# A change to a kernel

A Trainium2 kernel in Tile. Each change is traced through the code before it is run; then its result is given, and at the end why.

## The inputs

From the reference program:

~~~python
D_MODEL = 1024
BATCH = 1
SEQ = 2048
DEPTH = 2
GRID_W = 64
CTX_LEN = 256
EPS = 1e-6
ROPE_THETA = 10000.0
Q_BLOCK = 128
A_HEADS = 8
A_NOPE = 64
A_ROPE = 32
A_V = 64
A_QK = A_NOPE + A_ROPE
KV_LORA = 256
Q_LORA = 768
A_WIDTH = A_HEADS * A_V
B_HEADS = 4
B_DK = 64
B_DV = 128
B_KW = B_HEADS * B_DK
B_WIDTH = B_HEADS * B_DV
GATE_RANK = 16
GATE_TAU = 16.0
CHUNK = 64
C_HEADS = 16
C_HD = 64
C_WIDTH = C_HEADS * C_HD
WIN_ROWS = 8
WIN_COLS = 16
EVEN_SPLITS = (Q_LORA, KV_LORA, A_ROPE, A_WIDTH, B_KW, B_KW, B_WIDTH, 2 * GATE_RANK, B_WIDTH)
EVEN_IN = sum(EVEN_SPLITS)
ODD_IN = 4 * C_WIDTH
N_EVEN = (DEPTH + 1) // 2
N_ODD = DEPTH // 2
kernel_name = "hybrid_mla_gla_natten_prefix_dit"
_drawn_inputs = setup_inputs
def setup_inputs(seed: int = 0) -> dict:
    key = jax.random.key(seed)
    ks = jax.random.split(key, 23)
    D = D_MODEL
    def normal(i, shape, s=1.0):
        return s * jax.random.normal(ks[i], shape, jnp.float32)
    def gain(i, shape):
        return 1.0 + normal(i, shape, 0.05)
    return {
        "x": normal(0, (BATCH, SEQ, D)),
        "c": normal(1, (BATCH, D)),
        "ctx": normal(2, (BATCH, CTX_LEN, D)),
        "c_ctx": normal(3, (D,)),
        "norm_g": gain(4, (DEPTH, D)),
        "ada_w": normal(5, (DEPTH, D, 3 * D), 0.5 * D ** -0.5),
        "ada_b": normal(6, (DEPTH, 3 * D), 0.02),
        "ev_w_in": normal(7, (N_EVEN, D, EVEN_IN), D ** -0.5),
        "ev_q_norm": gain(8, (N_EVEN, Q_LORA)),
        "ev_w_uq": normal(9, (N_EVEN, Q_LORA, A_HEADS * A_QK), Q_LORA ** -0.5),
        "ev_kv_norm": gain(10, (N_EVEN, KV_LORA)),
        "ev_w_ukv": normal(11, (N_EVEN, KV_LORA, A_HEADS * (A_NOPE + A_V)), KV_LORA ** -0.5),
        "ev_q_gain": gain(12, (N_EVEN, A_QK)),
        "ev_k_gain": gain(13, (N_EVEN, A_QK)),
        "ev_gate_w": normal(14, (N_EVEN, 2, GATE_RANK, B_KW), GATE_RANK ** -0.5),
        "ev_gate_b": normal(15, (N_EVEN, 2, B_KW), 0.1),
        "ev_gla_norm": gain(16, (N_EVEN, B_WIDTH)),
        "ev_w_out": normal(17, (N_EVEN, A_WIDTH + B_WIDTH, D), (A_WIDTH + B_WIDTH) ** -0.5),
        "od_w_in": normal(18, (N_ODD, D, ODD_IN), D ** -0.5),
        "od_q_gain": gain(19, (N_ODD, C_HD)),
        "od_k_gain": gain(20, (N_ODD, C_HD)),
        "od_rpb": normal(21, (N_ODD, C_HEADS, 2 * WIN_ROWS - 1, 2 * WIN_COLS - 1), 0.1),
        "od_w_out": normal(22, (N_ODD, C_WIDTH, D), C_WIDTH ** -0.5),
    }
def setup_inputs(seed=0):
    import zlib
    import numpy as np
    out = dict(_drawn_inputs(seed))
    spreads = {}
    factors = {'ctx': 3.381,
     'norm_g': 4.144,
     'ada_b': 3.806,
     'ev_q_norm': 8.0,
     'ev_w_uq': 6.519,
     'ev_kv_norm': 8.0,
     'ev_q_gain': 8.0,
     'ev_k_gain': 8.0,
     'ev_gate_b': 8.0,
     'ev_gla_norm': 7.983,
     'od_q_gain': 8.0,
     'od_k_gain': 8.0,
     'od_rpb': 8.0}
    for name, (base, spread) in spreads.items():
        noise = np.random.default_rng([zlib.crc32(name.encode()), seed]).standard_normal(out[name].shape)
        drawn = base * np.exp(spread * noise) if base else spread * noise
        out[name] = jnp.asarray(drawn.astype(out[name].dtype))
    for name, factor in factors.items():
        out[name] = (out[name] * factor).astype(out[name].dtype)
    return out
~~~

## The kernel

This version passes the check below. Parts that the changes do not touch are left out, as marked.

~~~python
import numpy as np
from contextlib import ExitStack
import concourse.bacc as _bacc
import concourse.bass as bass
import concourse.tile as tile
from concourse import mybir
from concourse.bass_utils import run_bass_kernel_spmd
from concourse.masks import make_identity
F32 = mybir.dt.float32
F32R = mybir.dt.float32r
AF = mybir.ActivationFunctionType
ALU = mybir.AluOpType
AX = mybir.AxisListType
PSUM = bass.MemoryType.PSUM
P = 128
D = 1024
KD = D // P
SEQ = 2048
CTX = 256
T = SEQ + CTX
NT = T // P
NCT = CTX // P
EPS = 1e-6
A_HEADS, A_NOPE, A_ROPE, A_V = 8, 64, 32, 64
A_QK = A_NOPE + A_ROPE
# ... lines 26 to 28 left out
A_SCALE = A_QK ** -0.5
AXES = ((32, 8, 8), (64, 16, 16))
# ... lines 31 to 36 left out
def win_start(ax, q):
    n, w, _ = AXES[ax]
# ... lines 39 to 55 left out
def pieces(kind, ax, g, a, n):
    blocks, u = BLOCKS[kind][ax], AXES[ax][2]
    out = []
    for p in range(n):
# ... lines 60 to 62 left out
        else:
            out.append([p, i, 1])
    return out
class Kern:
    def __init__(self, tc, nc, ins, scr):
        self.tc, self.nc, self.i, self.scr = tc, nc, ins, scr
        self.n = 0
        self.ahead, self.calls, self.chain, self.marks = [], 0, None, {}
    def pool(self, es, name, bufs=1, space=None, **kw):
        if space is None:
            return es.enter_context(self.tc.tile_pool(name=name, bufs=bufs, **kw))
        return es.enter_context(self.tc.tile_pool(name=name, bufs=bufs, space=space, **kw))
    def tl(self, pool, shape, tag, dt=F32, bufs=None):
        self.n += 1
        kw = {} if bufs is None else {"bufs": bufs}
        return pool.tile(shape, dt, tag=tag, name=f"{tag}_{self.n}", **kw)
    def act(self, out, in_, func=AF.Copy, **kw):
        return self.nc.scalar.activation(out, in_, func, **kw)
    def load(self, out, in_):
        with self.tc.issue_after(self.chain.ins) if self.chain else ExitStack():
            self.chain = self.nc.sync.dma_start(out, in_)
        return self.chain
    def mm3(self, out, lhs, rhs, ks, start=True, stop=True):
        lh, ll = lhs
        rh, rl = rhs
        n = len(ks)
        for j, k in enumerate(ks):
            self.nc.tensor.matmul(out, lh(k), rh(k), start=start and j == 0, stop=False)
            self.nc.tensor.matmul(out, lh(k), rl(k), start=False, stop=False)
            self.nc.tensor.matmul(out, ll(k), rh(k), start=False, stop=stop and j == n - 1)
    def mm3_steps(self, out, lhs, rhs, ks):
        lh, ll = lhs
        rh, rl = rhs
        n = len(ks)
        for j, k in enumerate(ks):
            self.nc.tensor.matmul(out, lh(k), rh(k), start=j == 0, stop=False)
            self.nc.tensor.matmul(out, lh(k), rl(k), start=False, stop=False)
            yield self.nc.tensor.matmul(out, ll(k), rh(k), start=False, stop=j == n - 1)
    def weave(self, main, side, ratio, lag, head=0):
        due, done, over = -float(head * ratio), [], 0.0
        while True:
            with ExitStack() as es:
                n = len(done) - lag - 1 + int(over)
                if n >= 0:
                    es.enter_context(self.tc.issue_after(done[min(n, len(done) - 1)].ins))
                if next(main, self) is self:
                    break
            self.pump()
            due += ratio
            while due >= 1:
                due -= 1
                r = next(side, None)
                if r is None:
                    over += 1
                else:
                    done.append(r)
        for _ in side:
            pass
    def pump(self):
        self.calls += 1
        while self.ahead and self.calls % 4 == 0:
            with ExitStack() as es:
                for x in self.marks.values():
                    es.enter_context(self.tc.issue_after(x.ins))
                r = next(self.ahead[0], self)
            if r is not self:
                break
            self.ahead.pop(0)
    def drain(self):
        while self.ahead:
            for _ in self.ahead.pop(0):
                pass
    @staticmethod
    def cells(tiles, js, keep=lambda t, j: True, edge=2):
        n = len(tiles)
        groups = [tiles[:edge]] + [[t] for t in tiles[edge : n - edge]] + [tiles[n - edge :]]
        return [(t, j) for g in groups for j in js for t in g if keep(t, j)]
    def pair_steps(self, ps, blk, w):
        hi, lo = self.ring
        wh, wl = w
        for n in range(2):
            c = slice((blk + n) * P, (blk + n) * P + P)
            o = ps[:, n * 256 : n * 256 + 256].rearrange("p (a t) -> p a t", a=2)
            for j, k in enumerate(range(KD)):
                self.nc.tensor.matmul(o, wh(k)[:, c], hi[:, :, k, :], start=j == 0, stop=False)
                self.nc.tensor.matmul(o, wh(k)[:, c], lo[:, :, k, :], start=False, stop=False)
# ... lines 149 to 161 stand in the diff
        for n, (t, j) in enumerate(cells):
            yield from cell(t, j)
            if last["j", j] == n and done:
                done(j)
            for x in of(t):
                i = tiles.index(x) + self.hbufs
                if last["t", x] == n and i < len(tiles):
                    del hT[x]
                    hT[tiles[i]] = prep(tiles[i])
    def rpow(self, out, in_, mul, add):
        g = self.nc.gpsimd
        g.tensor_scalar(out=out, in0=in_, scalar1=mul, scalar2=add, op0=ALU.mult, op1=ALU.add)
        shp = list(out.shape)
        self.power = g.tensor_tensor(out=out, in0=out, in1=self.mhalf[:, : shp[1]], op=ALU.pow)
    def consts(self, es):
        nc = self.nc
        self.cp = self.pool(es, "const")
        cp = self.cp
        self.ident = self.tl(cp, [P, P], "ident")
        make_identity(nc, self.ident[:])
        self.mtwos = self.tl(cp, [P, 64], "mtwos")
        nc.gpsimd.memset(self.mtwos[:], -2.0)
        self.mhalf = self.tl(cp, [P, 8], "mhalf")
        nc.gpsimd.memset(self.mhalf[:], -0.5)
        self.ng = self.tl(cp, [P, 2, KD], "ng")
        nc.sync.dma_start(self.ng[:], self.i["norm_g"])
        self.modA = [self.tl(cp, [P, KD, 2], f"modA{l}") for l in range(2)]
        self.modB = [self.tl(cp, [P, KD, 2], f"modB{l}") for l in range(2)]
        self.condT = self.tl(cp, [P, KD, 2], "condT")
        cond = self.tl(cp, [P, KD, 2], "cond")
        nc.sync.dma_start(cond[:], self.i["cond"])
        th = self.tl(cp, [P, KD, 2], "condth")
        self.act(th[:], cond[:], AF.Tanh, scale=0.5)
        nc.vector.scalar_tensor_tensor(out=th[:], in0=th[:], scalar=1.0, in1=cond[:], op0=ALU.add, op1=ALU.mult)
        nc.vector.tensor_scalar(out=self.condT[:], in0=th[:], scalar1=0.5, scalar2=None, op0=ALU.mult)
        self.pick = self.tl(cp, [P, 2, 2], "pick")
        nc.gpsimd.memset(self.pick[:], 0.0)
        for c in range(2):
            nc.gpsimd.memset(self.pick[:, c, c : c + 1], 1.0)
        self.gates = self.scr("gates", (2, 2, D), F32)
        self.H = self.scr("H", (2, NT, P, D), F32)
    def ada_first(self, sp, pp, tags):
        nc = self.nc
        bias = self.tl(sp, [P, 2, KD], "adabc", bufs=1)
        nc.sync.dma_start(bias[:], self.i["ada_bc"])
        wide = self.tl(sp, [P, KD, 64], "cond64", bufs=1)
        nc.gpsimd.memset(wide[:], 0.0)
        nc.vector.tensor_copy(wide[:, :, :2], self.condT[:])
        sel = self.tl(sp, [P, 2], "adasel", bufs=1)
        nc.vector.tensor_tensor(out=sel[:], in0=self.ident[:, :2], in1=self.ident[:, 64:66], op=ALU.add)
        for n, b in enumerate((0, 2, 1, 3)):
            ps = self.tl(pp, [P, 512], tags[0], bufs=2)
            for hf in range(2):
                w = self.tl(sp, [P, 4, 512], "adaw", bufs=8)
                nc.sync.dma_start(w[:], self.i["ada_w"][0, :, b, hf * 4 : hf * 4 + 4, :])
                for k in range(4):
                    r = slice((k % 2) * 64, (k % 2) * 64 + 64)
                    nc.tensor.matmul(ps[r, :], wide[:, hf * 4 + k, :], w[:, k, :], start=hf == 0 and k < 2, stop=hf == 1 and k > 1)
            row = self.tl(sp, [P, 512], "adarow", bufs=2)
            self.act(row[:], ps[:])
            pt = self.tl(pp, [P, 512], tags[1], bufs=2)
            p3 = pt[:, :8].rearrange("p (j c) -> p j c", j=4)
            for j in range(4):
                nc.tensor.matmul(p3[:, j, :], row[:, j * P : j * P + P], sel[:], start=True, stop=True)
            s = slice((b % 2) * 4, (b % 2) * 4 + 4)
            col = lambda v: v.unsqueeze(2).to_broadcast([P, 4, 2])
# ... lines 228 to 279 left out
    def prep(self, l, t, src, pp, tag):
        return self.modulate(l, t, *self.transposed(t, src, pp, tag))
    def transposed(self, t, src, pp, tag, xp=None):
# ... lines 283 to 290 left out
        ps = [self.tl(pp, [P, 4, P], tag[0], bufs=tag[1]) for _ in range(2)]
# ... lines 292 to 307 left out
    def reload(self, l, t):
        nc, sp = self.nc, self.prp
        x = self.tl(sp, [P, D], "x", bufs=1)
        nc.sync.dma_start(x[:], self.H[l, t])
        h = x[:].rearrange("p (k t) -> p k t", k=KD)
        hi, lo = self.slots(t)
        self.act(hi, h)
        nc.vector.tensor_tensor(out=lo, in0=h, in1=hi, op=ALU.subtract)
        return hi, lo
    def split_w(self, *a, **kw):
        d = {}
        for _ in self.split_steps(d, 0, *a, **kw):
            pass
        return d[0]
    def split_steps(self, dst, key, wp, src, K, cols, tag, step, rows=None, stage=None, place=None):
        nc = self.nc
        sp, bufs, width = stage or (self.prp, self.wbufs, cols)
        if place is None:
            place = [self.tl(wp, [P, K, cols], tag + z, F32R, bufs=1) for z in "hl"]
        hi, lo = dst[key] = place
        for k0 in range(0, K, step):
            s = slice(k0, min(k0 + step, K))
            for c0 in range(0, cols, width):
                c = slice(c0, c0 + width)
                w = self.tl(sp, [P, s.stop - k0, width], "wraw", bufs=bufs)
                self.wload = nc.sync.dma_start(w[:], src[:, s, c])
# ... lines 334 to 343 left out
    def even_latent(self, ws, wrest, kept):
        nc, tc = self.nc, self.tc
        self.QT = self.scr("QT", (A_HEADS, 2, A_QK + 1, T), F32)
        self.KT = self.scr("KT", (A_HEADS, 2, A_QK + 1, T), F32)
        self.Vn = self.scr("Vn", (P, NT, 512), F32)
        self.Un = self.scr("Un", (NT, P, 1568), F32)
        with ExitStack() as es:
            pp = self.pool(es, "epA", bufs=2, space=PSUM, reuse_waits="tile")
            px = ("px", 2)
            hT, lat, nat, win = {}, {}, {}, {}
            with ExitStack() as es2:
# ... lines 355 to 357 left out
                hT[0] = self.modulate(0, 0, *rows)
                hi, lo = win[0] = [self.tl(ws, [P, KD, LAT_CHUNK], "W0" + z, F32R, bufs=1) for z in "hl"]
# ... lines 360 to 366 left out
            wp = self.pool(es, "ewA", side="left", reuse_waits="tile")
            sp = self.pool(es, "esA", bufs=2, side="left", reuse_waits="tile")
            hT[1] = self.prep(0, 1, self.i["xin"], pp, px)
            for j in (1, 2):
                win[j] = self.split_w(ws, self.i["w_lat"][:, j], KD, LAT_CHUNK, f"W{j}", 2)
            behind = self.wload
            vec = self.tl(wp, [P, 8], "lnorm")
            nc.sync.dma_start(vec[:], self.i["lat_norm"])
            qkg = self.tl(wp, [P, 4], "qkg")
            nc.sync.dma_start(qkg[:], self.i["qk_gain_col"])
            gr = self.tl(wp, [P, 2, 32], "grow")
            nc.sync.dma_start(gr[:], self.i["qk_gain_row"].partition_broadcast(P))
            wuq = self.split_w(ws, self.i["w_uq"], 6, 768, "WU", 1, rows=vec[:, 0:6])
            wkv = self.split_w(wp, self.i["w_ukv"], 2, 1024, "wkv", 1, rows=vec[:, 6:8])
            ct = self.tl(wp, [P, 16, 32], "cosT")
            sn = self.tl(wp, [P, 16, 32], "sinT")
# ... lines 383 to 386 left out
            for o in range(0, T, Q_LORA):
                nc.sync.dma_start(self.KT[:, 0, A_QK, o : o + Q_LORA], one[:8])
            def gemm(*ts):
                us = {}
                for j in range(3):
                    for t in ts:
                        hi, lo = hT[t]
                        ps = self.tl(pp, [P, LAT_CHUNK], "gm", bufs=2)
                        wh, wl = win[j]
# ... lines 396 to 400 left out
                for t in ts:
                    parts = hT.pop(t)
# ... lines 403 to 432 left out
            def up(t):
# ... lines 434 to 445 left out
                qn = self.tl(sp, [P, A_HEADS, A_QK], "qn")
                kn = self.tl(sp, [P, A_HEADS, A_QK], "kn")
                vn = self.tl(sp, [P, 8, 64], "vn", bufs=1)
                sk = self.tl(sp, [P, 2, 8], "sqk")
                for h2 in range(2):
                    ps = self.tl(pp, [P, 4, A_QK], "up")
# ... lines 452 to 469 left out
                sq3 = sq[:].rearrange("p (h d) -> p h d", h=8)
                self.act(sq3, qn[:], AF.Square)
                nc.vector.tensor_reduce(out=sk[:, 0, :], in_=sq3, axis=AX.X, op=ALU.add)
                self.rpow(sk[:, 0, :], sk[:, 0, :], 1.0 / A_QK, EPS)
                nc.vector.tensor_tensor(out=qn[:], in0=qn[:], in1=sk[:, 0, :].unsqueeze(2).to_broadcast([P, 8, A_QK]), op=ALU.mult)
                sq = self.tl(sp, [P, Q_LORA], "sql", bufs=1)
                sq3 = sq[:, :512].rearrange("p (h d) -> p h d", h=8)
                self.act(sq3, kn[:, :, :64], AF.Square)
                nc.vector.tensor_reduce(out=sk[:, 1, :], in_=sq3, axis=AX.X, op=ALU.add)
                nc.vector.tensor_scalar(out=sk[:, 1, :], in0=sk[:, 1, :], scalar1=ss[:, 2:3], scalar2=None, op0=ALU.add)
                self.rpow(sk[:, 1, :], sk[:, 1, :], 1.0 / A_QK, EPS)
                rk = sk[:, 1, :].unsqueeze(2)
                nc.vector.tensor_tensor(out=kn[:, :, :64], in0=kn[:, :, :64], in1=rk.to_broadcast([P, 8, 64]), op=ALU.mult)
                nc.gpsimd.tensor_tensor(out=kn[:, :, 64:], in0=kr.unsqueeze(1).to_broadcast([P, 8, 32]), in1=rk.to_broadcast([P, 8, 32]), op=ALU.mult)
                if t >= NCT:
                    rope(qn[:, :, 64:], qn[:, :, 64:], 0, t, A_HEADS)
                nat[t] = (qn, kn)
            def fin(t):
                qn, kn = nat.pop(t)
                both = [(0, qn, self.QT), (1, kn, self.KT)]
                for z, src, dst in both[::-1] if t == NT - 1 else both:
                    col = 2 * z + (0 if t < NCT else 1)
                    for h2 in range(2):
                        ps = self.tl(pp, [P, 4, P], "px" if z and t == NT - 1 else "tp")
                        for j in range(4):
                            nc.tensor.transpose(ps[:A_QK, j, :], src[:, h2 * 4 + j, :], self.ident[:])
                        if z and t == NT - 1:
                            hl = self.tl(sp, [P, 8, P], ("lth", "ltl")[h2], F32R, bufs=1)[:].rearrange("p (j s) t -> p j s t", s=2)
                        else:
                            hl = self.tl(sp, [P, 4, 2, P], "qkhl", F32R, bufs=2)
                        hi, lo = hl[:A_QK, :, 0, :], hl[:A_QK, :, 1, :]
                        self.act(hi, ps[:A_QK], AF.Copy, scale=qkg[:A_QK, col : col + 1])
                        nc.vector.scalar_tensor_tensor(out=lo, in0=ps[:A_QK], scalar=qkg[:A_QK, col : col + 1],
                                                       in1=hi, op0=ALU.mult, op1=ALU.subtract)
                        nc.sync.dma_start(
                            dst[h2 * 4 : h2 * 4 + 4, :, :A_QK, t * P : t * P + P].rearrange("h s d t -> d (h s) t"),
                            hl[:A_QK].rearrange("d h s t -> d (h s) t").bitcast(F32))
            ada = self.ada_steps([(0, 4), (0, 5)] + [(1, b) for b in range(6)], sp, pp, "tp")
            spare = []
            def first(t, j):
                if not spare:
                    x = self.tl(sp, [P, LAT_COLS], "u", bufs=2)
                    spare.extend(x[:, n * LAT_CHUNK : (n + 1) * LAT_CHUNK] for n in range(3))
                (hi, lo), (wh, wl) = kept[t], wrest[j]
                ps = self.tl(pp, [P, LAT_CHUNK], "gm", bufs=2)
                self.mm3(ps[:], (lambda k: hi[:, k, :], lambda k: lo[:, k, :]),
                         (lambda k: wh[:, k, :], lambda k: wl[:, k, :]), range(KD))
                u = spare.pop(0)
                self.act(u, ps[:])
                nc.scalar.dma_start(self.Un[t, :, (j - 2) * LAT_CHUNK : (j - 1) * LAT_CHUNK], u)
            ahead = (_ for j in (2, 3, 4) for _ in self.rest_steps(wrest, j, ws, f"W{j - 2}"))
            for s in range(NT + 2):
                if 0 < s < NT - 1:
                    with tc.issue_after(behind.ins) if s == 1 else ExitStack():
                        hT[s + 1] = self.prep(0, s + 1, self.i["xin"], pp, px)
                if s == 0:
                    gemm(0, 1)
                elif 1 < s < NT:
                    gemm(s)
                for _ in range((s > 1) + (s in (6, 10))):
                    with tc.issue_after(self.xload.ins):
                        next(ada, None)
                for f, d in ((up, 1), (fin, 2)):
                    if s >= NT - 1:
                        for _ in zip(range(3), ahead):
                            pass
# ... lines 536 to 541 stand in the diff
    def rest_steps(self, dst, j, wp, tag):
        o, w = sum(self.REST[:j]), self.REST[j]
        src = self.i["w_rest"][:, KD * o : KD * (o + w)].rearrange("p (k c) -> p k c", k=KD)
        return self.split_steps(dst, j, wp, src, KD, w, tag, 2)
    def even_rest(self, ws, win, hT):
        nc = self.nc
        self.zaT = self.scr("zaT", (4, P, T), F32)
        with ExitStack() as es:
# ... lines 550 to 556 stand in the diff
                    ps = self.tl(pp, [P, 512], "gm")
                    yield from self.pair_steps(ps, b, (lambda k: wh[:, k, :], lambda k: wl[:, k, :]))
                    u = self.tl(sp, [P, 512], "u", bufs=4)
                    gate(u, ps)
                    nc.gpsimd.dma_start(self.zaT[b : b + 2, :, t[0] * P : t[0] * P + 256].rearrange("j p t -> p j t"),
                                        u[:].rearrange("p (j t) -> p j t", j=2))
            def gate(u, ps):
                self.last_tanh = self.act(u[:], ps[:], AF.Tanh, scale=0.5)
                nc.vector.scalar_tensor_tensor(out=u[:], in0=u[:], scalar=1.0, in1=ps[:], op0=ALU.add, op1=ALU.mult)
            def cell(t, j):
                if j == 0:
                    yield from gated(t, j)
                    return
                hi, lo = hT[t]
                wh, wl = win[j]
                w = self.REST[j]
                ps = self.tl(pp, [P, 512], "gm")
                yield from self.mm3_steps(ps[:, :w], (lambda k: hi[:, k, :], lambda k: lo[:, k, :]),
                                          (lambda k: wh[:, k, :], lambda k: wl[:, k, :]), range(KD))
                u = self.tl(sp, [P, 512], "u", bufs=4)
                if j == 1:
                    gate(u, ps)
                    nc.gpsimd.dma_start(self.Un[t, :, 1056:], u[:])
                else:
                    self.act(u[:, :w], ps[:, :w])
                    nc.gpsimd.dma_start(self.Un[t, :, (j - 2) * 352 : (j - 1) * 352], u[:, :352])
            cells = []
# ... lines 584 to 606 stand in the diff
                            ps = self.tl(pp, [P, 512], "mx", bufs=6)
                            mm = nc.tensor.matmul(ps[:, :w], q[:A_QK, (t % 6) * P : (t % 6) * P + P], k[:A_QK, k0 : k0 + w], start=True, stop=True)
                            nc.vector.tensor_reduce(out=m[:, t, n : n + 1], in_=ps[:, :w], axis=AX.X, op=ALU.max)
                            yield mm
                        if t == 3 and post:
                            yield post()
                    mc = self.tl(sp, [P, NT], "mc", bufs=1)
                    nc.vector.tensor_reduce(out=mc[:], in_=m[:], axis=AX.X, op=ALU.max)
                    def post(h=h, mc=mc):
                        ps = self.tl(pp, [P, 512], "mx", bufs=6)
                        mm = nc.tensor.transpose(ps[:NT, :P], mc[:], self.ident[:])
                        r = self.tl(sp, [P, P], "mr", F32R, bufs=1)
                        self.act(r[:NT], ps[:NT, :P], AF.Copy, scale=-1.0)
                        nc.gpsimd.dma_start(self.QT[h, 0, A_QK].rearrange("(t p) -> t p", p=P), r[:NT].bitcast(F32))
                        return mm
                yield post()
            self.weave(gemms, maxes(), 1.06, 30, 32)
    @staticmethod
    def back_order():
        return list(range(NCT - 1, -1, -1)) + list(range(NT - 1, NCT - 1, -1))
    def gla(self, gp, gs, g1, gd, pp, tag):
        nc = self.nc
        g = nc.gpsimd
        H = 4
        self.gQ = self.scr("gQ", (NT, P, 512), F32)
        self.gO = self.scr("gO", (NT, P, 512), F32)
        self.gE = self.scr("gE", (NT, 2, 3, 512), F32)
        raw = self.tl(gs, [P, 512], "ge")
        nc.sync.dma_start(raw[:97], self.i["gate_w"])
        gw = self.tl(g1, [98, 512], "gw", F32R, bufs=1)
        self.act(gw[:97], raw[:97])
        nc.sync.dma_start(gw[97:98].bitcast(F32), gw[96:97].bitcast(F32))
        nc.vector.tensor_tensor(out=gw[64:97], in0=raw[64:97], in1=gw[64:97], op=ALU.subtract)
        tri = self.tl(g1, [P, 4, P], "tri", bufs=1)
        nc.sync.dma_start(tri[:], self.i["tri"])
        trr = self.tl(gp, [P, 2, P], "trr", F32R, bufs=1)
        self.act(trr[:], tri[:, :2, :])
        gn = self.tl(gp, [P, 4], "gn")
        nc.sync.dma_start(gn[:], self.i["gla_norm"])
        g.tensor_scalar(out=gn[:], in0=gn[:], scalar1=0.5, scalar2=None, op0=ALU.mult)
        rT = [self.tl(gp, [98, P], f"rT{j}", F32R) for j in range(2)]
        for r in rT:
            g.memset(r[96:98, :].bitcast(F32), 1.0)
        Dl = [self.tl(gd, [P, H, P], f"D{c}") for c in range(NT)]
        fac = [self.tl(gp, [P, 4, H], f"fac{c}") for c in range(NT)]
        bank = lambda: self.tl(pp, [P, 512], tag, bufs=2)
        z4 = lambda a: a.rearrange("p (h z d) -> p h z d", z=2, h=H)
        def front(c):
            ps = bank()
            u3 = self.tl(gs, [P, 3, 32], "gu3")
            nc.sync.dma_start(u3[:], self.Un[c, :, 1024:1056].unsqueeze(1).to_broadcast([P, 3, 32]))
            nc.tensor.transpose(ps[:96, :P], u3[:].rearrange("p n d -> p (n d)"), self.ident[:])
            r = rT[c % 2]
            self.act(r[:96, :], ps[:96, :P])
            nc.vector.tensor_tensor(out=r[32:64, :], in0=ps[32:64, :P], in1=r[32:64, :], op=ALU.subtract)
            yield
            lg = bank()
            nc.tensor.matmul(lg[:], r[:], gw[:], start=True, stop=True)
            e = self.tl(gs, [P, 512], "ge")
            self.act(e[:], lg[:], AF.Abs)
            self.act(e[:], e[:], AF.Exp, scale=-1.0)
            self.act(e[:], e[:], AF.Ln, bias=1.0)
            nc.vector.scalar_tensor_tensor(out=e[:], in0=lg[:], scalar=0.0, in1=e[:], op0=ALU.min, op1=ALU.subtract)
            nc.sync.dma_start(self.gE[c, :, 2], e[0::127])
            G = self.tl(g1, [P, 512], "gG", F32R, bufs=1)
# ... lines 672 to 687 left out
            tiles[c] = qt, kt
            yield
        def back(c):
            qt, kt = tiles.pop(c)
# ... lines 692 to 716 left out
            for h in range(H):
                for z in (1, 0):
                    with self.tc.issue_after(mm.ins) if mm else ExitStack():
# ... lines 720 to 741 left out
        tiles, inputs = {}, {}
# ... lines 743 to 765 left out
        scan(list(range(NT)), slice(0, 64), nc.gpsimd, "gsf")
# ... lines 767 to 825 left out
    def even_attention(self, ap, pp, hook):
        nc = self.nc
        blocks = [(0, CTX, [0, 1])] + [(CTX + 512 * b, 512, list(range(NT))) for b in range(4)]
        TT = NT // 3
        W = TT * P
        ring = [self.tl(ap, [P, 2, W], f"akh{n}", F32R, bufs=1) for n in range(4)]
        self.att_free = ring[0]
        for kh in ring:
            nc.gpsimd.memset(kh[A_QK : A_QK + 1].bitcast(F32), 1.0)
# ... lines 835 to 837 left out
        def keys(j, p):
            K[j, p] = kh = ring[(3 * j + p) % 4]
            for a, b in parts(j, p):
                nc.sync.dma_start(kh[:A_QK, :, a:b].bitcast(F32),
                                  self.KT[2 * j : 2 * j + 2, 0, :A_QK, p * W + a : p * W + b].rearrange("h p t -> p h t"))
                yield
        def low(j, p):
            L[j, p] = kl = self.tl(ap, [P, 2, W], "akl", F32R, bufs=3)
            for a, b in parts(j, p):
                nc.sync.dma_start(kl[:A_QK, :, a:b].bitcast(F32),
                                  self.KT[2 * j : 2 * j + 2, 1, :A_QK, p * W + a : p * W + b].rearrange("h p t -> p h t"))
# ... lines 849 to 854 left out
        def load(*gens):
            for g in gens:
                for _ in g:
                    pass
        def queries(j, q0, w):
            q = self.tl(ap, [P, 4, w], "aq" if w == 512 else "aqc", F32R, bufs=2 if w == 512 else 1)
            nc.sync.dma_start(q[:A_QK, :, :].bitcast(F32), self.QT[2 * j : 2 * j + 2, :, :A_QK, q0 : q0 + w].rearrange("h z p t -> p (h z) t"))
            self.qload = nc.sync.dma_start(q[A_QK : A_QK + 1, 0::2, :].bitcast(F32),
                                           self.QT[2 * j : 2 * j + 2, 0, A_QK : A_QK + 1, q0 : q0 + w].rearrange("h p t -> p h t"))
            return q, self.qload
        pend, late, O = [], [], {}
        def tail(j, nb, n, kt, pts):
# ... lines 867 to 872 left out
            if n == len(kts) - 1:
                late.append([1, j, nb])
        def end(j, nb):
            q0, w, _ = blocks[nb]
# ... lines 877 to 885 left out
        early, sums, first = {}, {}, {}
        for j in range(4):
            if j == 0:
                early[0], _ = queries(0, 0, CTX)
# ... lines 890 to 892 left out
                early[1], _ = queries(0, CTX, 512)
# ... lines 894 to 899 left out
            for nb, (q0, w, kts) in enumerate(blocks):
# ... lines 901 to 904 left out
                if j < 3 and nb in (2, 3):
                    with self.tc.issue_after(last.ins):
# ... lines 907 to 909 left out
                def add(n, pts):
                    for i in range(2):
                        if n == 0:
                            first[i] = pts[i]
                        else:
                            a = first[i] if n == 1 else acc[i]
                            self.add = nc.vector.tensor_tensor(out=acc[i][:, :w], in0=a[:, :w], in1=pts[i][:, :w], op=ALU.add)
                for n, kt in enumerate(kts):
# ... lines 918 to 920 left out
                    for i in range(2):
                        qh, ql = Q[:, 2 * i, :], Q[:, 2 * i + 1, :]
                        ps = self.tl(pp, [P, 512], "st", bufs=3)
                        nc.tensor.matmul(ps[:, :w], kh[: A_QK + 1, i, kq], qh[: A_QK + 1, :w], start=True, stop=False)
                        nc.tensor.matmul(ps[:, :w], kh[:A_QK, i, kq], ql[:A_QK, :w], start=False, stop=False)
                        mm = nc.tensor.matmul(ps[:, :w], kl[:A_QK, i, kq], qh[:A_QK, :w], start=False, stop=True)
                        pt = self.tl(ap, [P, 512], "apt", bufs=14)
                        ex = self.act(pt[:, :w], ps[:, :w], AF.Exp, scale=A_SCALE)
                        pts.append(pt)
# ... lines 930 to 932 left out
                    pend.append((j, nb, n, kt, pts))
                    with self.tc.issue_after(mm.ins):
                        if len(pend) == 6:
                            step_late()
                            for _ in range(4):
# ... lines 938 to 946 left out
    def ln_exp(self, after, es):
        with self.tc.issue_after(after.ins):
            r = self.nc.scalar.preload_act_table_set("natural_log_exp_and_others")
        es.enter_context(self.tc.issue_after(r.ins))
    def even_mix(self, e1, win, hT):
# ... lines 952 to 954 left out
        with ExitStack() as es:
            with ExitStack() as esa:
# ... lines 957 to 965 left out
                def hook(mm, ex):
                    count[0] += 1
                    if count[0] >= 174 and count[0] % 4 == 2:
                        with self.tc.issue_after(mm.ins), self.tc.issue_after(ex.ins), self.tc.issue_after(self.add.ins):
# ... lines 970 to 990 left out
                def later():
                    ws = weights()
                    for _ in range(6):
                        next(ws)
                        yield
                    for n, _ in enumerate(second):
                        if n % 2 and n < 18:
                            next(ws)
                        yield
                    esg.close()
                    ld.append(self.pool(es, "woX", bufs=2, side="right", reuse_waits="tile"))
                    for _ in ws:
# ... lines 1003 to 1007 left out
                for n, last in enumerate(att):
                    if n == 18:
                        for _ in slow:
                            pass
                        ld = ld[0]
                        with self.tc.issue_after(self.qload.ins):
                            gate = self.gate_load(0, 1, self.att_free[:].rearrange("p i w -> p (i w)")[:, :D].bitcast(F32))
                        for t, tag in zip(range(NCT), (("gl", 2), ("st", 3))):
# ... lines 1016 to 1022 left out
                            early.append(self.project_steps(hi, lo, x, gate, w, lambda tag=tag: self.tl(pp, [P, 512], tag[0], bufs=tag[1]),
                                                            lambda: self.tl(ap, [P, 512], "rc", bufs=2), self.x1[t * P : t * P + P, :]))
                    elif n == 19:
                        self.project_split(again[0][:], *again[1:])
                        with self.tc.issue_after(last.ins):
                            for _ in range(3):
                                mm = next(early[0])
                        break
                with self.tc.issue_after(mm.ins):
                    for _ in att:
                        pass
                with self.tc.issue_after(self.den.ins):
                    for steps in early:
                        for _ in steps:
                            pass
# ... lines 1038 to 1041 left out
            ws = [self.pool(e1, "owS", side="left", reuse_waits="tile")]
            self.todo = [2, 3]
            def ahead():
                yield from self.od_steps(win, ws)
                for t in range(2):
                    hT[t] = self.prep(1, t, self.x1, pp, ("pj", 4))
# ... lines 1048 to 1050 left out
            self.project(0, self.RT, [(t, t) for t in range(NCT, NT)], self.i["xin"], self.x1, w, sp, pp, ld, pre, gate, ahead=ahead())
        ws.append(self.pool(e1, "owT", side="left", reuse_waits="tile"))
        return ws
# ... lines 1054 to 1082 left out
    def project(self, l, RT, tiles, xsrc, dst, w, sp, pp, ld, pre, gate, z=None, ahead=iter(())):
        for t, o in tiles:
# ... lines 1085 to 1087 left out
            for _ in self.project_steps(hi, lo, x, gate[0], w, lambda: self.tl(pp, [P, 512], "pj", bufs=4),
                                        lambda: self.tl(sp if z is None else ld, [P, 512], "py"), dst[o * P : o * P + P, :]):
                pass
            next(ahead, None)
    OD_PLACE = {2: 0, 3: 1, 0: 2, 1: 3, 4: 0, 5: 1, 6: 2, 7: 3}
    def od_steps(self, dst, ws):
        nc, todo, raw, k = self.nc, self.todo, [], KD
        def split(w, parts, pool, n, k):
            hi, lo = parts
            lo.append(self.tl(pool, [P, 512], f"w{n}l{k}", F32R, bufs=1))
            self.act(hi[:, k, :], w[:])
            nc.vector.tensor_tensor(out=lo[k][:], in0=w[:], in1=hi[:, k, :], op=ALU.subtract)
        while raw or todo or k < KD:
            for i in range(2):
                if raw and (len(raw) >= 4 or k == KD and not todo):
                    split(*raw.pop(0))
                if k == KD and todo:
                    j, k = todo.pop(0), 0
                    n = self.OD_PLACE[j]
                    pool = ws[n // 2]
                    dst[j] = self.tl(pool, [P, KD, 512], f"w{n}h", F32R, bufs=1), []
                if k < KD:
                    w = self.tl(pool, [P, 512], f"w{n}l{k + 1}", bufs=1) if k < KD - 1 else self.tl(self.prp, [P, 512], "wraw", bufs=3)
                    nc.sync.dma_start(w[:], self.i["w_od"][:, j, k])
                    raw.append((w, dst[j], pool, n, k))
                    k += 1
            yield
    def od_ahead(self, dst, ws, *js):
        self.todo += js
        if not self.ahead:
            self.ahead.append(self.od_steps(dst, ws))
    def odd_qk(self, ws, win, hT):
# ... lines 1120 to 1126 left out
        with ExitStack() as es:
# ... lines 1128 to 1132 left out
            self.od_ahead(win, ws, 0, 1)
            pend, kt, out_k = [], {}, []
            def gated(t, j):
                wh, wl = win[j]
                for b in (0, 2):
                    ps = self.tl(pp, [P, 512], "gm", bufs=3)
                    for n, _ in enumerate(self.pair_steps(ps, b, (lambda k: wh[:, k, :], lambda k: wl[k][:]))):
                        if n == 4 and pend:
                            fin(*pend.pop(0))
                        if n % 4 == 1 and out_k:
                            with self.tc.issue_after(self.power.ins):
# ... lines 1144 to 1149 left out
            def cell(t, j):
# ... lines 1151 to 1153 left out
                hi, lo = hT[t]
                wh, wl = win[j]
# ... lines 1156 to 1158 left out
                for n, _ in enumerate(steps):
                    if n == 5 and pend and (len(pend) > 1 or j == 4):
                        fin(*pend.pop(0))
                    if n % 4 == 1 and out_k:
                        with self.tc.issue_after(self.power.ins):
# ... lines 1164 to 1178 left out
                pend.append((t, j, n))
# ... lines 1180 to 1218 left out
            done = lambda j: j in nxt and self.od_ahead(win, ws, nxt[j])
            cells = self.cells(list(range(NT)), (2, 3, 0, 1), lambda t, j: j > 1 or t >= NCT)[:-8]
            for j in (0, 1, 2, 3, 6, 4):
                cells += [((NT - 2, NT - 1), j)] if j == 6 else [(t, j) for t in (NT - 2, NT - 1)]
            for _ in self.stream(cells, hT, cell, lambda t: self.prep(1, t, self.x1, pp, ("px", 2)), done):
# ... lines 1224 to 1244 left out
    def odd_vz(self, ws, win, hT):
        nc = self.nc
        self.M1 = self.scr("M1", (16, SEQ), F32)
        NR, NC = (len(b) for b in BLOCKS["q"])
        with ExitStack() as es:
# ... lines 1250 to 1254 left out
            def cell(t, j):
                wh, wl = win[j]
# ... lines 1257 to 1265 left out
                hi, lo = hT[t]
# ... lines 1267 to 1335 left out
            cells = [((NT - 1, NT - 2), 7), (NT - 1, 5), (NT - 2, 5)]
            for t in range(NT - 4, 0, -2):
                cells += [(t + 1, 4), (t + 1, 5), ((t, t + 1), 6), ((t, t + 1), 7), (t, 4), (t, 5)]
            cells += [(t, j) for j in (4, 5) for t in (1, 0)]
            gemms = self.stream(cells, hT, cell, lambda t: self.reload(1, t))
            self.weave(gemms, maxes(), 0.57, 15)
    def odd_attention(self, out, right, left, wout):
        nc = self.nc
        self.RT1 = self.scr("RT1", (KD, P, SEQ), F32)
        NR, NC = (len(b) for b in BLOCKS["k"])
        with ExitStack() as es:
# ... lines 1347 to 1351 left out
            for g in range(4):
                steps += [("l", 4 * g + c) for c in range(4)]
                if g < 2:
                    steps.append(("c", g + 2))
# ... lines 1356 to 1370 left out
            def keys(j, c0, w, pool, tag):
# ... lines 1372 to 1374 left out
                ones[tag].append(k2)
# ... lines 1376 to 1417 left out
            def tail(n, pts, j, V, O, acc):
                g, c = divmod(n, 4)
                (r0, nr), (c0, w) = rect("k", g, c)
                done = {7: [0], 11: [1], 15: [2, 3]}.get(n, [])
                for bb in range(r0 // 8, (r0 + nr - 1) // 8 + 1):
                    a0, a1 = max(r0, bb * 8), min(r0 + nr, bb * 8 + 8)
                    for i in range(2):
                        mm = nc.tensor.matmul(O[bb][i * 64 : i * 64 + 64, a0 - bb * 8 : a1 - bb * 8, c0 : c0 + w],
                                              V[:, NCT + n, i * 64 : i * 64 + 64], pts[:, i, a0 - r0 : a1 - r0, :],
                                              start=False, stop=bb in done, skip_group_check=True)
# ... lines 1428 to 1431 left out
                late.extend([2, bb, j, O, acc] for bb in done)
# ... lines 1433 to 1476 left out
            first = self.tl(qa, [P, SEQ], "q10", bufs=2)[:, : NR * NC]
            mask(tabs[0], load_mask(first.rearrange("p (r c) -> p r c", r=NR)))
            kt.append(chunk(0, 0))
            V[0] = values(0)
            kt.append(chunk(0, 1))
# ... lines 1482 to 1501 left out
            for j in range(8):
                OA[j] = {}, {}
                for s, (kind, n) in enumerate(steps):
                    g, c = divmod(n, 4)
                    if j < 7:
# ... lines 1507 to 1517 left out
                        elif s == 10:
                            with self.tc.issue_after(self.psum.ins):
# ... lines 1520 to 1523 left out
                    if s in CHUNK and (j, s) not in ((0, 0), (7, 16)):
                        kt.append(chunk(j + (s == 16), CHUNK[s]))
# ... lines 1526 to 1554 left out
                    pend.append((tail_ctx if kind == "c" else tail, n, pts, j, V[j], *OA[j]))
                    if j == 7 and s > 3:
                        with self.tc.issue_after(ex.ins):
                            next(out_s, None)
                    if j == 7 and n == 11:
                        z0, r0 = [exps([P, KD, P]) for _ in range(2)]
# ... lines 1561 to 1563 left out
                    elif j == 7 and n == 12:
# ... lines 1565 to 1568 left out
                        hi0, lo0 = [exps([P, KD, P], F32R) for _ in range(2)]
                        self.project_split(r0[:, most_k, :], hi0[:, most_k, :], lo0[:, most_k, :])
                    if len(pend) == 6:
                        with self.tc.issue_after(mm.ins):
                            flush(4)
            for _ in out_s:
                pass
# ... lines 1576 to 1583 left out
            def ready(z, r, x, parts=None):
                nc.gpsimd.tensor_tensor(out=r[:], in0=r[:], in1=z[:], op=ALU.mult)
                hi, lo = parts or [exps([P, KD, P], F32R) for _ in range(2)]
# ... lines 1587 to 1589 left out
            first = steps_of(0, hi0, lo0, x0)
            got = {o: fetch(o) for o in (1, 2)}
            with self.tc.issue_after(mm.ins):
                for _ in range(6):
                    mm = next(first)
            with self.tc.issue_after(mm.ins):
                mm = flush(4)
            with self.tc.issue_after(mm.ins):
                for mm in first:
                    pass
            with self.tc.issue_after(mm.ins):
# ... lines 1601 to 1604 left out
            for o in range(1, NT - NCT):
# ... lines 1606 to 1609 left out
                for _ in steps_of(o, *got.pop(o)):
                    pass
                got[o + 1] = nxt
    def odd_tail(self, out):
        with ExitStack() as es:
            kcp, va, qb0, vb, tb, lp, ta, qa, kp, qb1 = [self.pool(es, "oa" + n, bufs=2, side="right", reuse_waits="tile")
                                                         for n in ("KC", "VA", "QB", "VB", "TB", "L", "TA", "QA", "KT", "QC")]
            left = self.pool(es, "wpX", side="left", reuse_waits="tile")
            self.odd_attention(out, (kcp, (va, vb), qa, (qb0, qb1), kp, (ta, tb), lp), left, {})
    def build(self, es, out):
        self.consts(es)
        with ExitStack() as e0:
            self.prep_pool(e0, "prp0", "right", 2, 2)
            ws = self.pool(e0, "ewS", side="left", reuse_waits="tile")
            win, hT = {}, {}
            self.even_latent(ws, win, hT)
            self.even_rest(ws, win, hT)
        with ExitStack() as e1:
            win, hT = {}, {}
            ws = self.even_mix(e1, win, hT)
            self.odd_qk(ws, win, hT)
            self.odd_vz(ws, win, hT)
        self.odd_tail(out)
def layout(I):
# ... lines 1634 to 1680 left out
    for kind in "kq":
        off, bad = [], []
        for ax, (_, w, u) in enumerate(AXES):
            start = lambda p: np.array([win_start(ax, x) for x in p.ravel()]).reshape(p.shape)
            at = np.array([p for _, p in BLOCKS[kind][ax]])[None, :]
            own = np.array([g * u for g, _ in BLOCKS[kind][ax]])[None, :] + np.arange(u)[:, None]
            k, q = (own, at) if kind == "k" else (at, own)
            off.append(np.clip(k - q + w - 1, 0, 2 * w - 2))
            bad.append(np.where((k >= start(q)) & (k < start(q) + w), 0, -1e30) * np.ones(off[ax].shape))
# ... lines 1690 to 1699 left out
def kernel(**inputs):
    arrays = layout({k: np.asarray(v) for k, v in inputs.items()})
    nc = _bacc.Bacc("TRN2", target_bir_lowering=False, num_devices=1)
    ins = {k: nc.dram_tensor(k, v.shape, mybir.dt.from_np(v.dtype), kind="ExternalInput").ap() for k, v in arrays.items()}
    out = nc.dram_tensor("out_0_dram", (1, SEQ, D), F32, kind="ExternalOutput").ap()
    with tile.TileContext(nc, schedule_with_timeline_sim=True) as tc:
        scr = lambda name, shape, dt: nc.dram_tensor(name, shape, dt, kind="Internal").ap()
        with ExitStack() as es:
            Kern(tc, nc, ins, scr).build(es, out[0])
    r = run_bass_kernel_spmd(nc, [arrays], core_ids=[0])
    return r.results[0]["out_0_dram"]
~~~

## The check

Each version is built for the chip and then run in the instruction-level simulator with its race detector on. The run must end, and the outputs must be finite and agree with the reference within bounds. A version can fail by a data race, a semaphore race, a deadlock, NaN or inf, wrong values, a read of memory that it has not written, or a refusal by the build. The simulator fills memory that was never written with NaN and refuses most reads of bytes that still belong to an earlier tile. Tile gives a tile its slot at its first write; tiles of one tag take their slots in the order in which the code first writes them, while other ready work may be reordered; a deadlock over slots is found when the kernel is built. The race detector takes semaphore waits and drains, with what follows from them, as order. Queue order serves between TensorE's matmuls and transposes, except in the row-tile case below; on another engine it does not order a compute instruction's write after an earlier compute instruction's read, whatever the distance. It also counts as data races, when nothing orders them, two engines on one PSUM bank and 32-partition quadrant, reads included; two matmuls from different row tiles of one tiling mode into one bank and quadrant; and two Pool instructions in which different Q7 cores both read or both write the same 16 partitions, the cores being counted from each operand's start partition. A wait on an engine's compute instruction covers its earlier compute instructions. Most reads of SBUF or PSUM bytes last written under another tensor's name are refused, padding included.

## Change 1, to the kernel above

~~~diff
--- before.py
+++ after.py
@@ -149,13 +149,13 @@
                 mm = self.nc.tensor.matmul(o, wl(k)[:, c], hi[:, :, k, :], start=False, stop=j == KD - 1)
                 if j % 2:
                     yield mm
-    def stream(self, cells, hT, cell, prep, done=None):
+    def stream(self, cells, hT, cell, prep, done=None, tiles=None):
         last, of = {}, lambda t: t if isinstance(t, tuple) else (t,)
         for n, (t, j) in enumerate(cells):
             last["j", j] = n
             for x in of(t):
                 last["t", x] = n
-        tiles = list(dict.fromkeys(x for t, _ in cells for x in of(t)))
+        tiles = tiles or list(dict.fromkeys(x for t, _ in cells for x in of(t)))
         for t in tiles[: self.hbufs]:
             if t not in hT:
                 hT[t] = prep(t)
@@ -536,6 +536,8 @@
                         if f == fin and s >= NT:
                             first(NT - 1, s - NT + 2)
                             first(NT - 2, s - NT + 2)
+                            if s > NT:
+                                first(NT - 1, 4)
                     if 0 <= s - d < NT:
                         f(s - d)
     REST = [512, 512, 352, 352, 352]
@@ -550,7 +552,9 @@
             wp = self.pool(es, "ewB", side="left", reuse_waits="tile")
             sp = self.pool(es, "esB", bufs=2, side="left", reuse_waits="tile")
             pp = self.pool(es, "epB", bufs=2, space=PSUM, reuse_waits="tile")
-            self.ahead += [self.rest_steps(win, 0, ws, "WU"), self.rest_steps(win, 1, wp, "wr1")]
+            for _ in self.rest_steps(win, 0, ws, "WU"):
+                pass
+            self.ahead.append(self.rest_steps(win, 1, wp, "wr1"))
             def gated(t, j):
                 wh, wl = win[j]
                 for b in (0, 2):
@@ -584,23 +588,27 @@
             for t in range(NT - 2, -1, -2):
                 both = (t, t + 1)
                 if t == NT - 2:
-                    cells += [(t + 1, 4), (t, 4), (both, 0), (t + 1, 1), (t, 1)]
+                    cells += [(t, 4), (both, 0), (t + 1, 1), (t, 1)]
                 elif t == 0:
                     cells += [(x, j) for j in (2, 3, 4) for x in (1, 0)] + [(both, 0), (1, 1), (0, 1)]
                 else:
                     cells += [(t + 1, j) for j in (2, 3, 4, 1)] + [(both, 0)] + [(t, j) for j in (2, 3, 4, 1)]
-            gemms = self.stream(cells, hT, cell, lambda t: self.reload(0, t))
+            gemms = self.stream(cells, hT, cell, lambda t: self.reload(0, t), tiles=list(range(NT))[::-1])
             def maxes():
                 post = None
+                self.drain()
+                behind = self.wload
                 for h in range(A_HEADS):
                     k = self.tl(sp, [P, T], "mk", F32R, bufs=2)
-                    nc.sync.dma_start(k[:A_QK].bitcast(F32), self.KT[h, 0, :A_QK])
+                    with self.tc.issue_after(behind.ins):
+                        nc.sync.dma_start(k[:A_QK].bitcast(F32), self.KT[h, 0, :A_QK])
                     m = self.tl(sp, [P, NT, 5], "mm")
                     nc.vector.memset(m[:], -3e38)
                     for t in range(NT):
                         if t % 6 == 0:
                             q = self.tl(sp, [P, 768], "mq", F32R)
-                            nc.sync.dma_start(q[:A_QK].bitcast(F32), self.QT[h, 0, :A_QK, t * P : t * P + 768])
+                            with self.tc.issue_after(behind.ins):
+                                nc.sync.dma_start(q[:A_QK].bitcast(F32), self.QT[h, 0, :A_QK, t * P : t * P + 768])
                         lim = CTX if t < NCT else T
                         for n, k0 in enumerate(range(0, lim, 512)):
                             w = min(512, lim - k0)
~~~

### Trace

1. Hunks in diff order.
   - `stream` gains `tiles=None`; given a list, it replaces the order derived from `cells`.
   - `even_latent` gains `first(NT - 1, 4)` when `s > NT`. It touches PSUM tag "gm", tag "u", W2h/W2l through `wrest[4]`, and `Un[17, :, 704:1056]`.
   - `even_rest` runs `rest_steps(win, 0, ws, "WU")` to its end at once; only index 1 ("wr1") goes into `self.ahead`.
   - `cells` loses (17, 4); `stream` receives `tiles` = 17, 16, ..., 0.
   - `maxes` starts with `self.drain()` and `behind = self.wload`; the "mk" and "mq" loads go under `issue_after(behind.ins)`.

2. Has `wrest[4]` been written when the new call reads it? `ahead` chains j = 2, 3, 4. Each has KD = 8 and step 2, so four trips with k0 = 0, 2, 4, 6, and twelve in all. Three are taken for each of `up` and `fin` once `s >= NT - 1 = 17`. In `zip(range(3), ahead)` the range ends first, so no step is swallowed. At s = 17 trips 1 to 6 run, and at s = 18 trips 7 to 12. At s = 19 the generator is only exhausted. `dst[key] = place` is set on trip 9, at s = 18. The new call runs at s = 19 under `f == fin`, after both. The split body is partly left out, but its twelve trips precede the read in program order, so Tile's RAW tracking covers it.

3. Do W2h/W2l still serve `gemm` when trip 9 refills them? The last `gemm` is at s = 17 (`1 < s < NT`), and trip 9 is emitted at s = 18. The new tile waits for the earlier tile's accessors. Nothing emitted after trip 9 reads the old W2, so no slot cycle arises.

4. Does the staging in `first` hold a fifth call? `spare` gets three 352-column slices at a time. Calls one to three (j=2 for 17, j=2 for 16, j=3 for 17) use the first "u" tile; call four (j=3 for 16) takes a second. Call five pops its slice 1, columns 352 to 704, which no other call uses. That slice is written by `self.act(u, ps[:])` and read by the `nc.scalar` DMA, with a tracked dependency. ACT reading PSUM and writing SBUF is legal, and the output is 352 fp32 columns, 1408 bytes, inside one 2 KiB bank as the Trainium skill's PSUM page requires. `mm3` puts start on its first matmul. "gm" has two buffers, and each is freed by its `act`.

5. Are the `Un` columns right? For j = 4 the slice is (4-2)*352 = 704 to 1056, the same columns that `cell` writes at j = 4. Tile 17 loses (17, 4) in `even_rest` and gains this write. `front(17)` reads 1024:1056, which now come from here. `REST` offsets select the same weights in both routes, since both read index 4, filled by `rest_steps`. `kept[17]` is read already by `first(NT - 1, 2)`, so it exists. Neither a missing nor a doubled write results.

6. Does `tiles` agree with the retirement logic? Derived order would now begin 16, 17 because (16, 4) is first; the passed list keeps 17, 16, which is what the old cells gave. Later groups give 15, 14 and so on, and the last gives 1, 0, so the list equals the former order. Tile 17 ends at cell (17, 1), and tile 16 at (16, 1). `if last["t", x] == n` fires for each, preparing `tiles[i]` at index + `hbufs`, as before. With the printed pairing and `self.ring`, tile 17 remains through the pair cell. The reload's writes into the ring follow the last reads in program order, and Tile tracks them. A middle group (t = 8) is unaltered.

7. Does `win[0]` exist and is it complete when the pair cell runs? The loop exhausts the generator before `gemms` is advanced. Its "WU" slots held `wuq`, [P, 6, 768] = 18432 bytes per partition; the new tile is [P, 8, 512] = 16384. The last reader is `up(17)`, emitted at s = 18. The staged "wraw" tiles rotate; for its slot each load waits for an earlier split.

8. Does `win[1]` arrive in time with less preceding work? `pump` advances `ahead` on every fourth call. Main steps: (16, 4) yields 8, the pair cell 2 × 8 = 16, so (17, 1) begins at step 25. `pump` calls 4, 8, 12, 16 do the four trips, and call 20 pops the generator. Step 25 then finds `win[1]` finished. The old schedule did four trips by call 16 for a cell starting at step 17, so four trips sufficing fits the printed loop.

9. What does `drain` do? In `weave`, due begins at -32 × 1.06 = -33.92; it reaches 1 at step 33 (34.98 - 33.92 = 1.06). `ahead` was popped at call 20, so `drain` finds nothing. `self.wload` is then wr1's last load, as `reload` does not assign it. `drain` is called from `maxes`, not from a generator in `ahead`, so no re-entry occurs.

10. Could `issue_after(behind.ins)` close a cycle? The "mk" and "mq" loads and `behind` are all on the SP queue, and `behind` is earlier in program order. `behind` waits for a "wraw" slot, hence earlier splits on other engines, and none of these reads "mk", "mq", "mx" or "mm". `weave` makes cells follow `done[...]` matmuls of `maxes`, but wr1's loads were emitted by step 16, with `done` still empty, and `pump` is outside that stack. The edge points backward only. It is NoSync, so it removes no wait: the KT and QT reads still depend on `fin`'s writes.

11. Balance: the riskiest new access is the read of `wrest[4]` in `first(NT - 1, 4)`, closed by the twelve trips of `zip(range(3), ahead)` done by s = 18. The next is `win[1]` at step 25, closed by call 16. Lines 334 to 343 left out leave slight doubt. The forecast is that the version passes.

Verdict before the run: it passes the check (chance of passing: 88 in 100).

### Result

The version passed the check. It also gave the right result on a Trainium2 chip.

## Why change 1 passed

A near version read memory that it had not written, or went out of bounds:

~~~text
RuntimeError: Attempt to read data for sbuf tensor WUh_854_5685 (id: 563) accessed memory that's potentially conflicting with
  - WUh_65_314 (line 78, 
~~~

From that version to this one:

~~~diff
--- before.py
+++ after.py
@@ -150,5 +150,5 @@
                 if j % 2:
                     yield mm
-    def stream(self, cells, hT, cell, prep, done=None):
+    def stream(self, cells, hT, cell, prep, done=None, tiles=None):
         last, of = {}, lambda t: t if isinstance(t, tuple) else (t,)
         for n, (t, j) in enumerate(cells):
@@ -156,5 +156,5 @@
             for x in of(t):
                 last["t", x] = n
-        tiles = list(dict.fromkeys(x for t, _ in cells for x in of(t)))
+        tiles = tiles or list(dict.fromkeys(x for t, _ in cells for x in of(t)))
         for t in tiles[: self.hbufs]:
             if t not in hT:
@@ -553,5 +553,7 @@
             sp = self.pool(es, "esB", bufs=2, side="left", reuse_waits="tile")
             pp = self.pool(es, "epB", bufs=2, space=PSUM, reuse_waits="tile")
-            self.ahead += [self.rest_steps(win, 0, ws, "WU"), self.rest_steps(win, 1, wp, "wr1")]
+            for _ in self.rest_steps(win, 0, ws, "WU"):
+                pass
+            self.ahead.append(self.rest_steps(win, 1, wp, "wr1"))
             def gated(t, j):
                 wh, wl = win[j]
@@ -592,5 +594,5 @@
                 else:
                     cells += [(t + 1, j) for j in (2, 3, 4, 1)] + [(both, 0)] + [(t, j) for j in (2, 3, 4, 1)]
-            gemms = self.stream(cells, hT, cell, lambda t: self.reload(0, t))
+            gemms = self.stream(cells, hT, cell, lambda t: self.reload(0, t), tiles=list(range(NT))[::-1])
             def maxes():
                 post = None
~~~

The most fragile place is the first pair cell. With (17, 4) moved to `even_latent`, only (16, 4) precedes it: eight main steps.

In the near version the "WU" generator sat in `self.ahead`. There `pump` advances it on calls divisible by four, and each trip fills two k (`rest_steps` passes step 2). Calls 4 and 8 therefore fill k = 0 to 3. The pair cell starts at step 9 and `pair_steps` yields after each odd j, so step 11 reads k = 4 and 5. Their trip comes only at call 12. Those bytes still held the earlier WU tile, most likely `wuq`. This fits the message: a read of WUh_854 conflicting with WUh_65.

In the kernel before change 1, (17, 4) and (16, 4) gave sixteen steps, so all four trips were done before step 17.

Here `for _ in self.rest_steps(win, 0, ws, "WU"): pass` emits every fill before `gemms` advances. "wr1" then takes calls 4, 8, 12 and 16, and (17, 1) starts at step 25.

The rule, from the code and the message: Tile orders a read only after writes already emitted, and the simulator refuses most reads of bytes last written under another tile. The near version on a chip: not run.

The trace in hindsight. Step 7 decided it, asking whether `win[0]` is complete when the pair cell runs; step 8 did the same count for "wr1", and its remark on the former sixteen steps names the old margin. The trace did not work out what lazy filling would have done, namely reach k = 4 at step 11 against a fill at call 12. Steps 2 and 8 rested partly on left-out lines of `split_steps`, where the yield stands; step 5 relied on left-out writes to `kept`. The pass settles for the checker the doubts about those lines, the staging in `first` and the `issue_after(behind.ins)` edges; the chip run gave the right result.

To carry over. When a change removes work ahead of a consumer whose weights are filled step by step by a pump, count the fill trips emitted before each slice is first read, and compare them with the consumer's step number.
